# A change to a kernel

A Trainium2 kernel in raw Bass. Each change is traced through the code before it is run; then its result is given, and at the end why.

## The inputs

From the reference program:

~~~python
D_MODEL = 1024
BATCH = 1
SEQ = 256
DEPTH = 1
CONV_DIM = 512
CONV_WIDTH = 31
GLA_HEADS = 4
GLA_DK = 128
GLA_DV = 256
GLA_LOWRANK = 16
GLA_TAU = 16.0
GLA_CHUNK = 64
QK_DIM = GLA_HEADS * GLA_DK
V_DIM = GLA_HEADS * GLA_DV
N_BRANCH = 2
N_GROUPS = 4
EXPERTS_PER_GROUP = 8
N_EXPERTS = N_GROUPS * EXPERTS_PER_GROUP
TOP_K = 2
D_EXPERT = 512
EPS = 1e-6
N_MOD = 6
IN_SIZES = (2 * CONV_DIM, QK_DIM, QK_DIM, V_DIM, V_DIM, GLA_LOWRANK, N_BRANCH * D_MODEL)
IN_DIM = 2 * CONV_DIM + 2 * QK_DIM + 2 * V_DIM + GLA_LOWRANK + N_BRANCH * D_MODEL
ATTN_GROUPS = ((128, 1), (512, 4), (2048, 16))
N_ATTN_GROUPS = len(ATTN_GROUPS)
HEADS_PER_GROUP = 6
ATTN_HEADS = N_ATTN_GROUPS * HEADS_PER_GROUP
HEAD_DIM = 64
ATTN_WIDTH = ATTN_HEADS * HEAD_DIM
ATTN_OUT_WIDTH = HEADS_PER_GROUP * HEAD_DIM
REL_BUCKETS = 32
REL_MAX_DISTANCE = 2048
POOL_WINDOWS = (2, 4, 8, 16)
POOL_WIDTH = D_MODEL
POOL_GROUP = POOL_WIDTH // len(POOL_WINDOWS)
SSD_INNER = D_MODEL
SSD_HEAD_DIM = 64
def setup_inputs(seed=0):
    out = dict(first_inputs(seed))
    for name, value in second_inputs(seed + 1).items():
        if name != "x":
            out[name + "_2"] = value
    return out
def setup_inputs(seed=0):
    import zlib
    import numpy as np
    out = dict(_drawn_inputs(seed))
    spreads = {}
    factors = {'g_norm1': 3.339,
     'b_dw': 8.0,
     'g_conv_ln': 6.402,
     'b_conv_ln': 8.0,
     'b_conv_pw': 8.0,
     'b_a2': 8.0,
     'g_gla_norm': 6.684,
     'g_norm2': 2.878,
     'b_router_g': 8.0,
     'b_router_e': 8.0,
     'rel_bias_2': 7.733,
     'ln1_g_2': 3.582,
     'b_gate_2': 8.0,
     'ssd_conv_b_2': 4.74,
     'ssd_norm_w_2': 6.52,
     'ln2_g_2': 4.694,
     'ffn_conv_b_2': 4.837,
     'final_g_2': 25.873,
     'ssd_d_2': 49.206}
    for name, (base, spread) in spreads.items():
        noise = np.random.default_rng([zlib.crc32(name.encode()), seed]).standard_normal(out[name].shape)
        drawn = base * np.exp(spread * noise) if base else spread * noise
        out[name] = __import__('jax').numpy.asarray(drawn.astype(out[name].dtype))
    for name, factor in factors.items():
        out[name] = (out[name] * factor).astype(out[name].dtype)
    return out
~~~

## The kernel

This version passes the check below. Parts that the changes do not touch are left out, as marked.

~~~python
from contextlib import ExitStack
import concourse.bass as bass
from concourse import mybir
import numpy as np
F32 = mybir.dt.float32
F32R = mybir.dt.float32r
U32 = mybir.dt.uint32
ALU = mybir.AluOpType
ACT = mybir.ActivationFunctionType
AX = mybir.AxisListType.X
P = 128
S = 256
# ... lines 13 to 15 left out
NS = 3
# ... lines 17 to 24 left out
COLS = [("g_norm1", 8), ("g_norm2", 8), ("g_final", 8), ("c", 8), ("b_ada", 48), ("b_ada_f", 16),
        ("w_dw", 124), ("b_dw", 4), ("g_conv_ln", 4), ("b_conv_ln", 4), ("b_conv_pw", 8), ("g_gla_norm", 8),
        ("ln1_g_2", 8), ("b_gate_2", 24), ("pool_scale_2", 8), ("ssd_conv_w_2", 48), ("ssd_conv_b_2", 12),
# ... lines 28 to 34 stand in the diff
    at, out = 0, {}
    for name, n in table:
# ... lines 37 to 40 left out
CONST_AT, NCONST = spans(CONSTS + CONSTS1)
NCONST0 = spans(CONSTS)[1]
NCONST1 = spans(CONSTS1[:2])[1]
def constants():
    c = np.zeros((P, NCONST), np.float32)
    def put(name, v):
        at, n = CONST_AT[name]
        c[:v.shape[0], at:at + n] = v
# ... lines 49 to 62 left out
    put("invcnt", np.broadcast_to(np.concatenate([1.0 / np.minimum(t, w) for w in WINDOWS]), (P, 4 * S)))
# ... lines 64 to 68 left out
    for g, (w, dil) in enumerate(((128, 1), (512, 4), (2048, 16))):
        ok = (dist >= 0) & (dist <= w) & (dist % dil == 0)
        oh[bucket[ok], g, np.arange(384)[ok]] = 1.0
# ... lines 72 to 77 stand in the diff
    def __init__(self, name):
        self.name, self.sem, self.at, self.count = name, None, {}, 0
    def up(self, label=None, by=1):
        self.count += by
        self.at[label] = self.count
        return self.sem, by
    def __getitem__(self, label):
        return self.sem, self.at.get(label, 1)
    def now(self):
        return self.sem, self.count
# ... lines 88 to 100 left out
        self.slot = None
def build(nc, T, out, scratch):
    ctx = ExitStack()
    with ctx:
        signals = []
        def signal(name):
            signals.append(Signal(name))
            return signals[-1]
# ... lines 109 to 117 left out
        banks = [ctx.enter_context(nc.psum_tensor(f"bank{i}", [P, 512], F32)) for i in range(8)]
        def shaped(v, *shape):
            names = "abcd"[:len(shape)]
            return v.rearrange(f"p ({' '.join(names)}) -> p {' '.join(names)}", **dict(zip(names, shape)))
        def flat(v):
            names = "abcd"[:len(v.shape) - 1]
            return v.rearrange(f"p {' '.join(names)} -> p ({' '.join(names)})")
# ... lines 125 to 139 left out
        consts = buf(NCONST0)
# ... lines 141 to 148 left out
        cact = buf(8)
        rstd = buf(256)
        aacc_at = top[0]
        aacc = buf(1024, 2, 512)
        base = top[0]
        sq = shaped(flat(xT), 8, 256)
        consts1 = buf(NCONST1)
# ... lines 156 to 187 left out
        ada_slots = [flat(gates)[:, 0:SLOT], flat(gates)[:, SLOT:2 * SLOT], flat(St)[:, 0:SLOT], arena[:, q_at:q_at + SLOT]]
        ada_slots2 = [arena[:, q_at:q_at + SLOT], flat(v), flat(St)[:, 0:SLOT]]
        def const(name):
            at, n = CONST_AT[name]
            return consts[:, at:at + n] if at < NCONST0 else consts1[:, at - NCONST0:at - NCONST0 + n]
# ... lines 193 to 198 stand in the diff
        rtab, wa2 = col("rtab", 0, 18), col("w_a2", 0, 512)
        wr = shaped(col("w_r", 0, 288), 8, 36)
# ... lines 201 to 255 left out
        py = shaped(flat(p0)[:, 0:2048], 8, 256)
# ... lines 257 to 274 left out
        def add_load(name, src, kt, n):
            slot = len(loads) % NS
# ... lines 277 to 320 left out
        x_hi = [shaped(f[:, 0:2048], 8, 256) for f in fines]
        x_lo = [shaped(f[:, 2048:4096], 8, 256) for f in fines]
# ... lines 323 to 328 left out
        BEFORE = dict(og=("gates", 7), merged1=("gla_o", 3), py=("gate2", 3), ys=("w_b", 3), merged2=("w_c", 3), u3=("w_o", 3))
# ... lines 330 to 335 left out
        NW = len(wides)
# ... lines 337 to 340 left out
        def general_of(e0, i):
            n = 96 + 3 * e0 + i
            kt, cs = ((8, 512), (8, 512), (4, 1024))[i]
            return n % NW, shaped(wides[n % NW], kt, cs), n
        x_in, consts_in, cols_in, consts1_in, oh_in = (signal(n) for n in ("x_in", "consts_in", "cols_in", "consts1_in", "oh_in"))
        row_out, rep_out, toep_in = (signal(n) for n in ("bias_row_out", "bias_rows_out", "toep_in"))
        out_written = [signal(f"out_written{i}") for i in range(4)]
        ada_in = [signal(f"ada_in{i}") for i in range(4)]
# ... lines 349 to 356 stand in the diff
        route, gathered, hid_v, expert_v, general_v, moe_h = (signal(n) for n in (
            "routed", "gathered", "hidden_by_vector", "experts_by_vector", "general_by_vector", "moe_added"))
        dtx_v, biased, soft_v, pT_out, ya_v, dt_v, yaF_out, pooled, conv2_v, ssd_v, ssd_l, ssd_y, ssd_n, ffn_v, down_v, last_v = (
            signal(n) for n in (
# ... lines 361 to 368 stand in the diff
            "u_turned_out", "routed_by_scalar", "silu_of_experts", "send_turned_out", "hidden_turned_out", "experts_by_scalar",
            "general_by_scalar"))
# ... lines 371 to 380 stand in the diff
        late, scores2, p_turned, weighed, ya_turned, branch_out, ssd_t, ssd_y_made, down_done, u_turned2 = (signal(n) for n in (
            "late_columns", "scores2", "weights_turned", "weighed", "attention_turned", "branch_out", "ssd_products", "ssd_y_made",
            "down_products", "out_turned"))
        branch_v = signal("gated_branch")
        held = {}
        def bank_of(done, label):
            return banks[held.get((done.name, label), 0)]
        def lo_done(n, half):
            return (w_lo_v if pieces[n].low == "vector" else w_lo_g)[n, half]
        def out_of(name):
            return out_v if name in ON_VECTOR else out_a
        def ada_slot(f):
            if f < 8:
                return f % 4, ada_slots[f % 4], f - 4 if f >= 4 else None
# ... lines 395 to 402 stand in the diff
        LEVEL_PIECES = (3, 3, 2, 2, 2, 2, 2)
# ... lines 404 to 409 left out
        def tensor_program(e):
# ... lines 411 to 419 left out
            def misc(done, label):
                b = state["misc"][turn[0] % len(state["misc"])]
                turn[0] += 1
                return take(b, done, label)
            def make(half_at):
                p, half = pieces[half_at // 2], half_at % 2
# ... lines 426 to 434 left out
                for j in range(2 if p.name in ROWS else p.width // P):
                    for k in range(4):
                        kt = 4 * half + k
                        o = bank[:, j * 256:j * 256 + 256]
                        for i, (w, x) in enumerate(((hi, xh), (hi, xl), (lo, xh))):
                            start, stop = j + kt + i == 0, kt == KT - 1 and i == 2
                            if p.name in ROWS:
                                ins = e.matmul(o, x[:, kt, j * P:j * P + P], w[:, k, :], start=start, stop=stop,
                                               skip_group_check=True)
                            else:
                                ins = e.matmul(o, w[:, k, j * P:j * P + P], x[:, kt, :], start=start, stop=stop,
                                               skip_group_check=True)
                ins.then_inc(*products_of.up((p.n, half)))
            def advance(name, n):
                for _ in range(n):
                    assert pieces[state["split"] // 2].name == name, (pieces[state["split"] // 2].name, name)
                    for _ in range(2):
                        state["split"] += 1
                        flush(NU - 1)
            def flush(left=0):
# ... lines 455 to 468 stand in the diff
                bank = misc(rstd_a, i)
                e.wait_ge(*sq_a[i])
                for k in range(KT):
                    if k == 4:
                        e.wait_ge(*sq_v[i])
                    ins = e.matmul(bank[:, 0:256], ones, sq[:, k, :], start=k == 0, stop=k == KT - 1)
                ins.then_inc(*norm_sum.up(i))
            e.wait_ge(*consts_in[0])
            e.wait_ge(*x_in[0])
            for tc in range(2):
                for g in range(2):
                    bank = misc(h_in, (tc, g))
                    for j in range(4):
# ... lines 482 to 487 stand in the diff
            for g in range(3):
# ... lines 489 to 495 stand in the diff
            advance("k", 1)
            bank = misc(logit, "a1")
            e.wait_ge(*scaled_v[0, 6])
            e.wait_ge(*scaled_a[0, 7])
            for k in range(KT):
                ins = e.matmul(bank[0:16, 0:256], wa1[:, k, :], u[:, k, :], start=k == 0, stop=k == KT - 1)
            ins.then_inc(*small_made.up("a1"))
            for tc in range(2):
                bank = misc(logit, ("lg", tc))
                if tc == 0:
                    e.wait_ge(*logit["a1"])
# ... lines 507 to 515 stand in the diff
                for tc in range(2):
                    if hh == 0:
                        e.wait_ge(*logit["lg", tc])
                    if hh == tc == 0:
                        e.wait_ge(*consts1_in[0])
                    ins = e.matmul(bank[:, tc * P:tc * P + P], lgT[:, tc, hh * P:hh * P + P], u64, start=True, stop=True)
                ins.then_inc(*small_made.up(("cum", hh)))
# ... lines 523 to 526 left out
            for li in range(7):
# ... lines 528 to 530 left out
                else:
                    qs, ks = q, kk
                    e.wait_ge(*out_a["k", 1])
                for tc in range(2):
                    bank = misc(masked, ("ps", li, tc))
                    for hh in range(4):
# ... lines 537 to 542 stand in the diff
                    advance(name, 1)
                done += LEVEL_PIECES[li]
                if li == STATES_AT:
                    ke3 = shaped(ke, 4, 256)
                    e.wait_ge(*decay_v["kd"])
                    for tc in range(2):
                        bank = misc(kd_out, tc)
                        for hh in range(4):
                            ins = e.transpose(bank[:, hh * P:hh * P + P], ke3[:, hh, tc * P:tc * P + P], ident)
                        ins.then_inc(*kd_turned.up(tc))
                    e.wait_ge(*out_a["v", 3])
# ... lines 554 to 591 left out
            for tc in range(2):
                for g in range(2):
                    bank = misc(og_out, (tc, g))
                    for j in range(4):
                        m = 4 * g + j
                        ins = e.transpose(bank[:, j * P:j * P + P], on[:, tc, m * P:m * P + P], ident)
                    ins.then_inc(*on_turned.up((tc, g)))
            e.wait_ge(*act_on["conv"])
            for m0 in range(0, 8, 2):
                bank = misc(out_v, ("pw", m0))
                if m0 % 4 == 0:
                    e.wait_ge(*ring_in[load_at["pw", m0 // 4] % NS]["pw", m0 // 4])
                for j in range(2):
                    m = m0 + j
                    for k in range(4):
# ... lines 607 to 622 stand in the diff
            for tc in range(2):
# ... lines 624 to 628 left out
            for tc in range(2):
                for g in range(2):
                    bank = misc(uT_out, (tc, g))
# ... lines 632 to 653 left out
            for pair in range(16):
                i = pair % 2
                for wn in range(2):
                    bank = take(wn, (silu_a, hid_v)[wn], pair)
                    for th in range(2):
                        s, slot, n = wide_of(pair, 2 * wn + th)
# ... lines 660 to 662 left out
                        for k in range(4):
                            for x in range(2):
                                ins = e.matmul(bank[64 * x:64 * x + 64, :], xg[:, i, 4 * th + k, 64 * x:64 * x + 64],
                                               slot[:, x, k, :], start=th == 0 and k == 0, stop=th == 1 and k == 3,
                                               skip_group_check=True)
# ... lines 668 to 683 left out
                for th in range(2):
                    s, slot, n = wide_of(pair, 4 + th)
# ... lines 686 to 709 left out
            with e.If_ne(reg, 0):
# ... lines 711 to 724 left out
                for x in range(NE):
                    hb = x % 2
                    for wn in range(2):
                        s, slot, n = general_of(x, wn)
# ... lines 729 to 741 left out
                    s, slot, n = general_of(x, 2)
# ... lines 743 to 893 left out
            def outputs(n):
# ... lines 895 to 903 left out
                for j in range(4):
                    o = bank[64 * (j % 2):64 * (j % 2) + 64, (j // 2) * P:(j // 2) * P + P]
                    hd = h0 + j
                    ins = e.matmul(o, xT2[:, tc, hd * 64:hd * 64 + 64], Lbs[i][:, j * P:j * P + P], start=True, stop=not tc,
                                   skip_group_check=True)
                    if tc:
                        ins = e.matmul(o, S0[:, hd * 64:hd * 64 + 64], Cds[i][:, j * P:j * P + P], start=False, stop=True,
                                       skip_group_check=True)
# ... lines 912 to 970 left out
        def vector_program(e):
# ... lines 972 to 974 left out
            def ts(o, a, s_1, f1, s_2=None, f2=None):
                if f2 is None:
                    return e.tensor_scalar(o, a, s_1, None, f1)
                return e.tensor_scalar(o, a, s_1, s_2, f1, f2)
            def stt(o, a, s, b, f1, f2):
                return e.scalar_tensor_tensor(out=o, in0=a, scalar=s, in1=b, op0=f1, op1=f2)
# ... lines 981 to 1050 left out
            def advance(name, n):
                for _ in range(n):
                    p = pieces[state["split"] // 2]
                    assert p.name == name, (p.name, name)
                    for half in range(2):
                        at = state["split"]
                        if p.low == "vector":
                            hi, lo = (x[:, 0:4 * p.width] for x in w_parts[int(p.n >= PIECES1)][at % NU])
                            e.wait_ge(*w_hi_a[p.n, half])
                            tt(lo, flat(p.slot[:, 4 * half:4 * half + 4, :]), hi.bitcast(F32), ALU.subtract).then_inc(
                                *w_lo_v.up((p.n, half)))
                        state["split"] += 1
                        flush(NU - 1)
            def flush(left=0):
                while state["split"] - state["made"] > left:
                    made(state["made"])
                    state["made"] += 1
            def x_low(name, src, g):
                at = slice(4 * g, 4 * g + 4)
# ... lines 1070 to 1094 stand in the diff
                    e.wait_ge(*cols_in[0])
                tt(mod[:, m0:m0 + n], banks[7][:, m0:m0 + n], bias, ALU.add).then_inc(*mod_out.up(i))
            def gain(i, g, sc):
                e.wait_ge(*mod_out[i])
                stt(am[:, 8 * i:8 * i + 8], mod[:, sc:sc + 8], 1.0, col(g, 0, 8), ALU.add, ALU.mult).then_inc(*mod_out.up(f"am{i}"))
            def norm_rows(i, x):
                tt(sq[:, 4:8, :], x[:, 4:8, :], x[:, 4:8, :], ALU.mult).then_inc(*sq_v.up(i))
            def norm_apply(i, x):
                e.wait_ge(*rstd_a[i])
                e.reciprocal(rstd, rstd).then_inc(*normed.up((i, "r")))
                e.wait_ge(*normed[i, "r"])
                for g in range(2):
                    tt(sq[:, 4 * g:4 * g + 4, :], x[:, 4 * g:4 * g + 4, :], repeat(rstd, 4), ALU.mult).then_inc(*normed.up((i, g)))
            def norm_scale(i, scale_col, shift_col, o, split=None):
                for k in range(0, KT, 2):
                    if k % 4 == 0:
                        e.wait_ge(*normed[i, k // 4])
                    if shift_col:
                        ins = ts(o[:, k, :], sq[:, k, :], scale_col(k), ALU.mult, shift_col(k), ALU.add)
                    else:
                        ins = ts(o[:, k, :], sq[:, k, :], scale_col(k), ALU.mult)
                    ins.then_inc(*scaled_v.up((i, k)))
                    if split and k % 4 == 2:
                        x_low(split, o, k // 4)
            for tc in range(2):
                for g in range(2):
# ... lines 1121 to 1133 stand in the diff
            e.wait_ge(*mod_out["am0"])
            norm_scale(0, lambda k: am[:, k:k + 1], lambda k: mod[:, k:k + 1], u, "u1")
            advance("q", 1)
            advance("k", 1)
            e.wait_ge(*fills["a1"])
            e.wait_ge(*small_made["a1"])
            e.tensor_copy(a1[0:16, :], bank_of(logit, "a1")[0:16, 0:256]).then_inc(*logit.up("a1"))
            e.wait_ge(*rep_out[0])
            for tc in range(2):
                e.wait_ge(*small_made["lg", tc])
                e.tensor_copy(lgT[:, tc, :], bank_of(logit, ("lg", tc))[:, :]).then_inc(*logit.up("copy"))
            e.wait_ge(*logit["copy"])
            stt(lx, lgT, -1.0, lgT, ALU.mult, ALU.max).then_inc(*logit.up("abs"))
            e.wait_ge(*softplus["ln"])
            for tc in range(2):
# ... lines 1149 to 1159 stand in the diff
            fill = ["a"] * 2 + ["r"] * 4 + ["v"] * 4 + ["gates"] * 8
            e.wait_ge(*out_a["gt", 1])
# ... lines 1162 to 1189 left out
            for li in range(7):
# ... lines 1191 to 1202 left out
                for tc in range(2):
                    e.wait_ge(*scores[li, tc])
                    ps = shaped(bank_of(masked, ("ps", li, tc))[:, :], 4, P)
                    if li == 0:
                        tt(attn[:, tc, :, :], ps, mk, ALU.mult).then_inc(*masked.up(("ps", li, tc)))
                    else:
                        if li > 1:
# ... lines 1210 to 1216 stand in the diff
                if li == STATES_AT:
                    e.wait_ge(*decay_a["qb"])
                    tt(flat(qb), qf, e1, ALU.mult).then_inc(*decay_v.up("qb"))
                    b3 = shaped(bf, 16, 64)
                    e.wait_ge(*decay_a["r2", 5])
                    tt(shaped(dq, 16, 64), b3, b3[:, :, 63:64].to_broadcast([P, 16, 64]), ALU.subtract).then_inc(*decay_v.up("dlast"))
                    e.wait_ge(*decay_a["kd"])
                    e.wait_ge(*scores[5, 1])
# ... lines 1225 to 1304 left out
            for tc in range(2):
# ... lines 1306 to 1309 left out
                ex, sel, tmp = t[:, 12:16], t[:, 16:24], t[:, 24:56]
# ... lines 1311 to 1649 left out
        def scalar_program(e):
            state = dict(split=0, made=0)
            def act(o, i, f, bias=0.0, scale=1.0):
                return e.activation(o, i, f, bias=bias, scale=scale)
# ... lines 1654 to 1700 left out
            def advance(name, n):
                for _ in range(n):
                    p = pieces[state["split"] // 2]
                    assert p.name == name, (p.name, name)
                    e.wait_ge(*ring_in[load_at[name, p.i] % NS][name, p.i])
                    for half in range(2):
                        at = state["split"]
                        if at // 2 < PIECES1:
                            if at >= NU:
                                e.wait_ge(*products_of[(at - NU) // 2, at % 2])
                        elif at < 2 * PIECES1 + NU:
                            e.wait_ge(*sent[15])
                        else:
                            e.wait_ge(*products_of[(at - NU) // 2, at % 2])
                        hi = w_parts[int(p.n >= PIECES1)][at % NU][0][:, 0:4 * p.width]
                        act(hi, flat(p.slot[:, 4 * half:4 * half + 4, :]), ACT.Copy).then_inc(*w_hi_a.up((p.n, half)))
                        state["split"] += 1
                        flush(NU - 1)
            def flush(left=0):
                while state["split"] - state["made"] > left:
                    made(state["made"])
                    state["made"] += 1
            def x_high(name, src, g):
                if name in BEFORE:
                    prior, i = BEFORE[name]
                    e.wait_ge(*products_of[at_piece[prior, i], g])
                at = slice(4 * g, 4 * g + 4)
                act(x_hi[int(at_piece[FIRST[name], 0] >= PIECES1)][:, at, :], src[:, at, :], ACT.Copy).then_inc(*x_hi_a.up((name, g)))
            def norm_rows(i, x):
                act(sq[:, 0:4, :], x[:, 0:4, :], ACT.Square).then_inc(*sq_a.up(i))
                e.wait_ge(*norm_sum[i])
                act(rstd, bank_of(rstd_a, i)[:, 0:256], ACT.Sqrt, bias=eps, scale=1.0 / D).then_inc(*rstd_a.up(i))
            def norm_scale(i, scale_col, shift_col, o, split=None):
                for k in range(1, KT, 2):
                    if k % 4 == 1:
                        e.wait_ge(*normed[i, k // 4])
                    act(o[:, k, :], sq[:, k, :], ACT.Identity, scale=scale_col(k), bias=shift_col(k) if shift_col else 0.0).then_inc(
                        *scaled_a.up((i, k)))
                    if split and k % 4 == 3:
# ... lines 1740 to 1754 stand in the diff
            norm_rows(0, h)
            for g in range(3):
                e.wait_ge(*rep_made[g])
                act(rep[0:6, g, :], bank_of(rep_on, g)[0:6, 0:384], ACT.Copy).then_inc(*rep_on.up(g))
            e.wait_ge(*rep_on[2])
            e.dma_start(bass.AP(scratch.tensor, P * rows, [[384, 6], [6 * 384, 3], [1, 384]]), rep[0:6, :, :]).then_inc(
                *row_out.up(0, 16))
# ... lines 1762 to 1768 stand in the diff
            act(lx, lx, ACT.Exp, scale=-1.0).then_inc(*softplus.up("exp"))
# ... lines 1770 to 1777 left out
            def decays(li):
# ... lines 1779 to 1781 left out
                act(e1, dq, ACT.Relu, scale=-1.0).then_inc(*decay_a.up(("r1", li)))
# ... lines 1783 to 1786 left out
                act(e1, e1, ACT.Exp, scale=-1.0).then_inc(*decay_a.up(("e1", li)))
                e.wait_ge(*decay_a["r2", li])
                act(e2, e2, ACT.Exp, scale=-1.0).then_inc(*decay_a.up(("e2", li)))
            decays(0)
            for li in range(7):
# ... lines 1792 to 1798 stand in the diff
                if li == STATES_AT:
# ... lines 1800 to 1803 left out
                    act(e2, dq, ACT.Exp, scale=-1.0).then_inc(*decay_a.up("kd"))
                    act(dec, b3[:, :, 63], ACT.Exp).then_inc(*decay_a.up("dec"))
                    for tc in range(2):
                        e.wait_ge(*kd_turned[tc])
                        act(kdT[:, tc, :, :], shaped(bank_of(kd_out, tc)[:, :], 4, P), ACT.Copy).then_inc(*kd_out.up(tc))
# ... lines 1809 to 1811 left out
            for tc in range(2):
                for g in range(2):
                    e.wait_ge(*o_made[tc, g])
                    for j in range(2):
                        i = tc * 4 + 2 * g + j
                        if i:
                            e.wait_ge(*o_sq.now())
                        else:
                            e.wait_ge(*attn_g[6, 1])
                        e.activation(junk, bank_of(o_norm, (tc, g))[:, j * 256:j * 256 + 256], ACT.Square, bias=0.0, scale=1.0,
                                     accum_out=ss[:, i:i + 1]).then_inc(*o_sq.up(i))
            e.wait_ge(*o_sq[7])
# ... lines 1824 to 1830 stand in the diff
            ins.then_inc(*act_on.up("conv"))
            e.wait_ge(*out_a["r", 3])
            for g in range(2):
                act(r[:, 4 * g:4 * g + 4, :], r[:, 4 * g:4 * g + 4, :], ACT.Silu).then_inc(*act_on.up(("r", g)))
# ... lines 1835 to 1862 stand in the diff
                    act(uT[:, tc, 512 * g:512 * g + 512], bank_of(uT_out, (tc, g))[:, :], ACT.Copy).then_inc(*uT_out.up((tc, g)))
            for tc in range(2):
                t = rt[:, 128 * tc:128 * tc + 128]
                e.wait_ge(*route["ex", tc])
                e.activation(t[:, 12:16], t[:, 12:16], ACT.Exp, bias=0.0, scale=1.0, accum_out=t[:, 1:2]).then_inc(*route_a.up(("ex", tc)))
# ... lines 1868 to 1945 left out
            for g in range(4):
                e.wait_ge(*branch_out["pool", g])
                for j in range(2):
                    ins = act(py[:, 2 * g + j, :], bank_of(py_out, g)[:, j * 256:j * 256 + 256], ACT.Copy,
                              scale=col("pool_scale_2", 2 * g + j))
# ... lines 1951 to 2036 left out
        def gpsimd_program(e):
            state = dict(split=0)
            def advance(name, n):
                for _ in range(n):
                    p = pieces[state["split"] // 2]
                    assert p.name == name, (p.name, name)
                    for half in range(2):
                        if p.low == "gpsimd":
                            hi, lo = (x[:, 0:4 * p.width] for x in w_parts[int(p.n >= PIECES1)][state["split"] % NU])
                            e.wait_ge(*w_hi_a[p.n, half])
# ... lines 2047 to 2068 stand in the diff
            advance("q", 1)
            e.memset(a1[0:17, :], 1.0).then_inc(*fills.up("a1"))
            advance("q", 1)
            advance("k", 2)
            e.memset(zp[:, :, 0:30], 0.0).then_inc(*fills.up("zp"))
# ... lines 2074 to 2078 left out
            for li in range(7):
                for tc in range(2):
                    if li:
                        e.wait_ge(*masked["ps", li, tc])
                        if li > 1:
                            e.wait_ge(*attn_g[li - 1, tc])
                        e.tensor_tensor(attn[:, tc, :, :], attn[:, tc, :, :], shaped(tmp2[tc], 4, P), ALU.add).then_inc(
                            *attn_g.up((li, tc)))
# ... lines 2087 to 2100 stand in the diff
            advance("q2", 5)
            advance("k2", 5)
# ... lines 2103 to 2109 left out
            e.memset(p2[:, :, 0:8], 0.0).then_inc(*fills.up("p12"))
            e.memset(xb[:, :, 0:3], 0.0).then_inc(*fills.up("xb"))
# ... lines 2112 to 2122 left out
            for i in range(11):
                at = 2 * (i % 4)
                if i < 2:
                    e.wait_ge(*down_hi["x", i])
                    e.tensor_tensor(x_lo[1][:, at:at + 2, :], hidF[:, 2 * i:2 * i + 2, :], x_hi[1][:, at:at + 2, :].bitcast(F32),
                                    ALU.subtract).then_inc(*down_g.up(("x", i)))
# ... lines 2129 to 2131 left out
                e.tensor_tensor(lo, w_down[i][:, 1, :], hi.bitcast(F32), ALU.subtract).then_inc(*down_g.up(("w", n)))
        def sync_program(e):
            def ada(j):
# ... lines 2135 to 2141 stand in the diff
            def load(name, n=1):
                for i in range(n):
                    label = (name, first[name]) if name in first else name
                    at = load_at[label]
                    prior = at - NS
                    if prior >= 0 and not LOADS1 <= at < LOADS1 + NS:
                        kind = names[prior]
                        if kind in at_piece:
                            e.wait_ge(*lo_done(at_piece[kind], 1))
                        elif kind[0] == "down":
                            e.wait_ge(*down_v["w", 2 * kind[1]])
                            e.wait_ge(*down_g["w", 2 * kind[1] + 1])
                        else:
                            e.wait_ge(*fp32_done(kind))
                    elif prior >= 0:
                        e.wait_ge(*sent[15])
                    slot, src = loads[at]
                    e.dma_start(slot, src).then_inc(*ring_in[at % NS].up(label, 16))
                    if name in first:
                        first[name] += 1
            names = list(load_at)
            first = {n[0]: 0 for n in names if isinstance(n, tuple)}
            def fp32_done(kind):
# ... lines 2165 to 2168 left out
                if kind[0] == "pw":
                    return conv_out[4 * kind[1] + 2]
                return branch_out["w_a", 4 * kind[1] + 2]
            e.dma_start(xT, T["x"].rearrange("o (t p) d -> p (o t) d", p=P)).then_inc(*x_in.up(0, 16))
            e.dma_start(consts, T["consts"][:, 0:NCONST0]).then_inc(*consts_in.up(0, 16))
# ... lines 2174 to 2184 stand in the diff
            ada(5)
            load("gt", 1)
            ada(6)
            load("a", 2)
            ada(7)
            load("r", 3)
            ada(8)
            load("r", 1)
            load("v", 2)
            ada(9)
            load("v", 2)
# ... lines 2196 to 2207 stand in the diff
                s, slot, n = wide_of(pair, i)
                src = (w1v, w1v, w3v, w3v, w2v, w2v)[i]
                kt = 4 if i < 4 else 2
                if n >= NW:
                    prior, pi = (n - NW) // 6, (n - NW) % 6
                    e.wait_ge(*(up_made[prior, pi] if pi < 4 else down_made[prior, pi - 4]))
# ... lines 2214 to 2220 stand in the diff
                    e.dma_start(slot[:, x, :, :], src[pair, :, x, kt * (i % 2):kt * (i % 2) + kt, :]).then_inc(
                        *wide_in[s].up(n, 16))
# ... lines 2223 to 2228 left out
            with e.If_ne(reg, 0):
                e.wait_ge(*sent[15])
                for x in range(NE):
                    for i, name in enumerate(("w1", "w3", "w2")):
                        s, slot, n = general_of(x, i)
# ... lines 2234 to 2314 left out
def kernel(**inputs):
# ... lines 2316 to 2321 left out
    T, feed = {}, {}
    for n, a in arrays.items():
        feed["in_" + n] = a
        T[n] = nc.dram_tensor("in_" + n, a.shape, F32, kind="ExternalInput").ap()
# ... lines 2326 to 2330 left out
~~~

## The check

Each version is built for the chip and then run in the instruction-level simulator with its race detector on. The run must end, and the outputs must be finite and agree with the reference within bounds. A version can fail by a data race, a semaphore race, a deadlock, NaN or inf, wrong values, a read of memory that it has not written, or a refusal by the build. The simulator fills memory that was never written with NaN and refuses most reads of bytes that still belong to an earlier tile.

## Change 1, to the kernel above

~~~diff
--- before.py
+++ after.py
@@ -28,7 +28,7 @@
         ("ssd_d_2", 8), ("ssd_norm_w_2", 8), ("ln2_g_2", 8), ("ffn_conv_w_2", 132), ("ffn_conv_b_2", 44),
         ("final_g_2", 8), ("router_b", 36), ("dt_bias", 16), ("a_log", 16), ("eps", 1), ("rtab", 18), ("w_a2", 512),
         ("w_a1", 128), ("w_dt", 128), ("w_r", 288)]
-CONSTS = [("ident", 128), ("ones", 128), ("u128", 128), ("before", 128), ("invcnt", 4 * 256), ("iota", 64)]
+CONSTS = [("ident", 128), ("ones", 128), ("u128", 128), ("before", 128), ("invcnt", 4 * 256), ("iota", 64), ("sel", 1)]
 CONSTS1 = [("u64", 128), ("masks", 7 * 128), ("oh", 3 * 384)]
 CAP = 64
 def spans(table):
@@ -72,6 +72,7 @@
         oh[32, g, ~ok] = -1e30
     put("oh", oh.reshape(33, -1))
     put("before", (i[:, None] < i[None, :]) * 1.0)
+    put("sel", (i % 32 == 0)[:, None] * 1.0)
     put("iota", np.broadcast_to(np.arange(64), (P, 64)))
     return c
 class Signal:
@@ -193,6 +194,7 @@
         ident, ones, u128, before = (const(n) for n in ("ident", "ones", "u128", "before"))
         invcnt = shaped(const("invcnt"), 4, 256)
         iota = const("iota")
+        sel = const("sel")
         eps = col("eps")
         u64 = const("u64")
         masks = shaped(const("masks"), 7, 128)
@@ -349,8 +351,8 @@
         ring_in = [signal(f"ring_in{i}") for i in range(NS)]
         wide_in = [signal(f"wide_in{i}") for i in range(NW)]
         general_in = [signal(f"general_in{i}") for i in range(NW)]
-        h_in, ada_sum, normed, scaled_v, x_lo_v, w_lo_v, out_v = (signal(n) for n in (
-            "h_in", "ada_sum", "normed", "scaled_by_vector", "x_lo", "w_lo_by_vector", "pieces_out_by_vector"))
+        h_in, ada_row_v, normed, scaled_v, x_lo_v, w_lo_v, out_v = (signal(n) for n in (
+            "h_in", "ada_rows_by_vector", "normed", "scaled_by_vector", "x_lo", "w_lo_by_vector", "pieces_out_by_vector"))
         sq_v, mod_out, logit, cum, decay_v, masked, states_out, conv, lnorm_v, o_norm, og_out = (signal(n) for n in (
             "squared_by_vector", "mod_out", "decay_logits", "cumulated", "decay_by_vector", "masked", "states_out", "conv_taps",
             "layer_norm_by_vector", "o_normed", "o_gated"))
@@ -361,8 +363,8 @@
                 "dt_in", "scores_biased", "maxima", "weights_turned_out", "attention_out", "dt_by_vector", "attention_turned_out",
                 "pooled", "conv2_by_vector", "ssd_in_by_vector", "ssd_decay_by_vector", "ssd_out", "ssd_normed", "ffn_conv",
                 "down_x_lo_by_vector", "ends_by_vector"))
-        cact_on, ada_prod, sq_a, rstd_a, scaled_a, x_hi_a, w_hi_a, out_a = (signal(n) for n in (
-            "cact", "ada_products", "squared_by_scalar", "rms", "scaled_by_scalar", "x_hi", "w_hi", "pieces_out_by_scalar"))
+        cact_on, ada_row_a, sq_a, rstd_a, scaled_a, x_hi_a, w_hi_a, out_a = (signal(n) for n in (
+            "cact", "ada_rows_by_scalar", "squared_by_scalar", "rms", "scaled_by_scalar", "x_hi", "w_hi", "pieces_out_by_scalar"))
         rep_on, softplus, decay_a, kd_out, lnorm_a, o_sq, act_on = (signal(n) for n in (
             "bias_rows", "softplus", "decay_by_scalar", "kd_turned_out", "layer_norm_by_scalar", "o_squared", "activated"))
         uT_out, route_a, silu_a, send_out, hidT_out, expert_a, general_a = (signal(n) for n in (
@@ -371,10 +373,10 @@
         gate_sig, exps, dt_a, py_out, xc_on, ssd_a, ssd_e, ssd_q, ffn_a, down_hi = (signal(n) for n in (
             "gates_on", "weights", "dt_by_scalar", "py_out", "xc_on", "ssd_in_by_scalar", "ssd_decay_by_scalar", "ssd_squared",
             "ffn_silu", "down_x_hi"))
-        fills, ada_sum_g, w_lo_g, attn_g, down_g = (signal(n) for n in (
-            "fills", "ada_sum_by_gpsimd", "w_lo_by_gpsimd", "attn_added", "down_x_lo_by_gpsimd"))
-        x_turned, norm_sum, ada_mod, rep_made, products_of, small_made, scores, kd_turned, states, ln_sum, o_made, on_turned, conv_out = (
-            signal(n) for n in ("x_turned", "norm_sum", "ada_mod", "bias_rows_made", "products", "decay_in", "scores", "kd_turned",
+        fills, w_lo_g, attn_g, down_g = (signal(n) for n in (
+            "fills", "w_lo_by_gpsimd", "attn_added", "down_x_lo_by_gpsimd"))
+        x_turned, norm_sum, ada_sum, ada_mod, rep_made, products_of, small_made, scores, kd_turned, states, ln_sum, o_made, on_turned, conv_out = (
+            signal(n) for n in ("x_turned", "norm_sum", "ada_sum", "ada_mod", "bias_rows_made", "products", "decay_in", "scores", "kd_turned",
                                 "states", "layer_norm_sum", "o_made", "o_turned", "conv_out"))
         router, u_turned, gather, up_made, send_turned, hid_turned, down_made, sent, general_t = (signal(n) for n in (
             "router", "u_turned", "gather", "expert_up", "send_turned", "hidden_turned", "expert_down", "sent", "general_products"))
@@ -395,8 +397,8 @@
             if f < 20:
                 return (f - 8) % 3, ada_slots[(f - 8) % 3], f - 3 if f >= 11 else f - 4
             return (f - 20) % 3, ada_slots2[(f - 20) % 3], f - 3 if f >= 23 else None
-        def ada_done(f):
-            return (ada_sum if f < 20 else ada_sum_g)[f // 2, f % 2]
+        def ada_row(j):
+            return ada_row_v if j < 10 else ada_row_a
         def ada_source(f):
             w, c0 = (T["w_ada"][0], 512 * (f // 2)) if f < 24 else (T["w_ada_f"], 512 * (f // 2 - 12))
             return w[512 * (f % 2):512 * (f % 2) + 512, c0:c0 + 512].rearrange("(t p) n -> p t n", p=P)
@@ -455,14 +457,27 @@
                 while state["split"] - state["made"] > left:
                     make(state["made"])
                     state["made"] += 1
+            def ada_sums(j):
+                bank = misc(ada_row(j), j)
+                for f in (2 * j, 2 * j + 1):
+                    s, mem, _ = ada_slot(f)
+                    slot = shaped(mem, 4, 512)
+                    e.wait_ge(*ada_in[s][f])
+                    if f == 0:
+                        e.wait_ge(*cact_on[0])
+                    for k in range(4):
+                        kt = 4 * (f % 2) + k
+                        ins = e.matmul(bank[32 * k:32 * k + 32, :], cact[:, kt:kt + 1].to_broadcast([P, 32]), slot[:, k, :],
+                                       start=f % 2 == 0, stop=f % 2 == 1, skip_group_check=True)
+                    ins.then_inc(*ada_sum.up(f))
             def ada_to_mod(j):
-                e.wait_ge(*ada_done(2 * j + 1))
+                e.wait_ge(*ada_row(j)[j])
                 if j == 4:
                     e.wait_ge(*mod_out[0])
                 if j == 10:
                     e.wait_ge(*mod_out[1])
                 for m in range(4):
-                    ins = e.matmul(banks[7][:, 4 * j + m:4 * j + m + 1], aacc[:, j % 2, m * P:m * P + P], ones[:, 0:1],
+                    ins = e.matmul(banks[7][:, 4 * j + m:4 * j + m + 1], aacc[:, j % 2, m * P:m * P + P], sel,
                                    start=True, stop=True)
                 ins.then_inc(*ada_mod.up(j))
             def norm(i):
@@ -482,6 +497,8 @@
                         ins = e.transpose(bank[:, j * P:j * P + P], xT[:, tc, (4 * g + j) * P:(4 * g + j + 1) * P], ident)
                     ins.then_inc(*x_turned.up((tc, g)))
             norm(0)
+            ada_sums(0)
+            ada_sums(1)
             ada_to_mod(0)
             e.wait_ge(*cols_in[0])
             e.wait_ge(*oh_in[0])
@@ -489,7 +506,9 @@
                 bank = misc(rep_on, g)
                 e.matmul(bank[0:6, 0:384], rtab[0:33, 6 * g:6 * g + 6], oh[0:33, g, :], start=True,
                          stop=True).then_inc(*rep_made.up(g))
+            ada_sums(2)
             ada_to_mod(1)
+            ada_sums(3)
             ada_to_mod(2)
             ada_to_mod(3)
             advance("q", 2)
@@ -507,9 +526,12 @@
                 e.matmul(bank[:, :], a1[0:17, tc * P:tc * P + P], wa2[0:17, :], start=True, stop=True).then_inc(
                     *small_made.up(("lg", tc)))
             advance("k", 1)
+            ada_sums(4)
             advance("gt", 1)
+            ada_sums(5)
             ada_to_mod(4)
             advance("gt", 1)
+            ada_sums(6)
             ada_to_mod(5)
             for hh in range(4):
                 bank = misc(cum, hh)
@@ -537,6 +559,8 @@
                         ins = e.matmul(bank[:, hh * P:hh * P + P], ks[:, hh, tc * P:tc * P + P], qs[:, hh, tc * P:tc * P + P],
                                        start=True, stop=True)
                     ins.then_inc(*scores.up((li, tc)))
+                if li < 3:
+                    ada_sums(7 + li)
                 if li < 4:
                     ada_to_mod(6 + li)
                 for name in fill[done:done + LEVEL_PIECES[li]]:
@@ -607,16 +631,23 @@
                         ins = e.matmul(bank[:, j * 256:j * 256 + 256], w_pw[m // 4][:, k, (m % 4) * P:(m % 4) * P + P],
                                        sig[:, k, :], start=k == 0, stop=k == 3)
                 ins.then_inc(*conv_out.up(m0))
+            ada_sums(10)
+            advance("gla_o", 2)
+            ada_sums(11)
             ada_to_mod(10)
-            advance("gla_o", 3)
+            advance("gla_o", 2)
+            flush()
+            ada_sums(12)
             ada_to_mod(11)
-            advance("gla_o", 1)
-            flush()
-            advance("w_out", 4)
-            flush()
+            advance("w_out", 2)
+            ada_sums(13)
             ada_to_mod(12)
+            advance("w_out", 2)
+            flush()
+            ada_sums(14)
             ada_to_mod(13)
             norm(1)
+            ada_sums(15)
             bank = misc(route, "logits")
             e.wait_ge(*scaled_v[1, 6])
             e.wait_ge(*scaled_a[1, 7])
@@ -1070,25 +1101,11 @@
                 ph = int(at_piece[FIRST[name], 0] >= PIECES1)
                 e.wait_ge(*x_hi_a[name, g])
                 tt(x_lo[ph][:, at, :], src[:, at, :], x_hi[ph][:, at, :].bitcast(F32), ALU.subtract).then_inc(*x_lo_v.up((name, g)))
-            def sum_ada(j):
-                o = aacc[:, j % 2, :]
-                for half in range(2):
-                    f = 2 * j + half
-                    s, mem, _ = ada_slot(f)
-                    slot = shaped(mem, 4, 512)
-                    e.wait_ge(*ada_in[s][f])
-                    if f == 0:
-                        e.wait_ge(*cact_on[0])
-                    for k in range(4):
-                        cc = cact[:, 4 * half + k:4 * half + k + 1]
-                        if half == k == 0:
-                            if j >= 2:
-                                e.wait_ge(*ada_mod[j - 2])
-                            ins = ts(o, slot[:, k, :], cc, ALU.mult)
-                        else:
-                            e.wait_ge(*ada_sum.now())
-                            ins = stt(o, slot[:, k, :], cc, o, ALU.mult, ALU.add)
-                        ins.then_inc(*ada_sum.up((j, half) if k == 3 else None))
+            def rows_ada(j):
+                e.wait_ge(*ada_sum[2 * j + 1])
+                if j >= 2:
+                    e.wait_ge(*ada_mod[j - 2])
+                e.tensor_copy(aacc[:, j % 2, :], bank_of(ada_row_v, j)[:, :]).then_inc(*ada_row_v.up(j))
             def mod_of(i, m0, n, bias):
                 e.wait_ge(*ada_mod[(m0 + n) // 4 - 1])
                 if i == 0:
@@ -1121,13 +1138,13 @@
                     e.wait_ge(*x_turned[tc, g])
                     e.tensor_copy(h[:, 4 * g:4 * g + 4, tc * P:tc * P + P], shaped(bank_of(h_in, (tc, g))[:, :], 4, P)).then_inc(
                         *h_in.up((tc, g)))
-            sum_ada(0)
             e.wait_ge(*h_in[1, 1])
             norm_rows(0, h)
-            sum_ada(1)
+            rows_ada(0)
+            rows_ada(1)
             norm_apply(0, h)
-            sum_ada(2)
-            sum_ada(3)
+            rows_ada(2)
+            rows_ada(3)
             advance("q", 1)
             mod_of(0, 0, 16, col("b_ada", 0, 16))
             gain(0, "g_norm1", 8)
@@ -1149,11 +1166,11 @@
                 stt(lgT[:, tc, :], bank_of(logit, ("lg", tc))[:, :], 0.0, lx[:, tc, :], ALU.min, ALU.subtract).then_inc(
                     *logit.up(("lg", tc)))
             advance("k", 1)
-            sum_ada(4)
+            rows_ada(4)
             advance("gt", 1)
-            sum_ada(5)
+            rows_ada(5)
             advance("gt", 1)
-            sum_ada(6)
+            rows_ada(6)
             for hh in range(4):
                 e.wait_ge(*small_made["cum", hh])
                 e.tensor_copy(bcs[:, hh, :], bank_of(cum, hh)[:, 0:256]).then_inc(*cum.up(hh))
@@ -1210,7 +1227,7 @@
                             e.wait_ge(*attn_g[li - 1, tc])
                         tt(shaped(tmp2[tc], 4, P), ps, mk, ALU.mult).then_inc(*masked.up(("ps", li, tc)))
                 if li < 3:
-                    sum_ada(7 + li)
+                    rows_ada(7 + li)
                 for name in fill[done:done + LEVEL_PIECES[li]]:
                     advance(name, 1)
                 done += LEVEL_PIECES[li]
@@ -1740,15 +1757,10 @@
                         e.wait_ge(*scaled_v[i, k - 1])
                         e.wait_ge(*scaled_a[i, k])
                         x_high(split, o, k // 4)
-            def products_ada(j):
-                for half in range(2):
-                    f = 2 * j + half
-                    s, mem, _ = ada_slot(f)
-                    slot = shaped(mem, 4, 512)
-                    e.wait_ge(*ada_in[s][f])
-                    for k in range(4):
-                        ins = act(slot[:, k, :], slot[:, k, :], ACT.Copy, scale=cact[:, 4 * half + k:4 * half + k + 1])
-                    ins.then_inc(*ada_prod.up(f))
+            def rows_ada(j):
+                e.wait_ge(*ada_sum[2 * j + 1])
+                e.wait_ge(*ada_mod[j - 2])
+                act(aacc[:, j % 2, :], bank_of(ada_row_a, j)[:, :], ACT.Copy).then_inc(*ada_row_a.up(j))
             e.wait_ge(*cols_in[0])
             act(cact, col("c", 0, 8), ACT.Silu).then_inc(*cact_on.up(0))
             e.wait_ge(*h_in[1, 1])
@@ -1762,7 +1774,7 @@
             advance("q", 1)
             e.wait_ge(*mod_out["am0"])
             norm_scale(0, lambda k: am[:, k:k + 1], lambda k: mod[:, k:k + 1], u, "u1")
-            e.wait_ge(*ada_sum[3, 1])
+            e.wait_ge(*ada_sum[7])
             advance("q", 1)
             advance("k", 1)
             e.wait_ge(*logit["abs"])
@@ -1792,7 +1804,7 @@
                 if li < 5:
                     decays(li + 1)
                 if li == 3:
-                    e.wait_ge(*ada_sum[9, 1])
+                    e.wait_ge(*ada_sum[19])
                 for name in fill[done:done + LEVEL_PIECES[li]]:
                     advance(name, 1)
                 done += LEVEL_PIECES[li]
@@ -1824,7 +1836,6 @@
             act(rs, ss, ACT.Sqrt, bias=eps, scale=1.0 / 256).then_inc(*o_sq.up("rs"))
             e.wait_ge(*ln_sum["var"])
             act(mu, banks[0][:, 0:256], ACT.Sqrt, bias=eps, scale=1.0 / 512).then_inc(*lnorm_a.up("rstd"))
-            products_ada(10)
             e.wait_ge(*lnorm_v["scaled"])
             for m in range(4):
                 ins = act(sig[:, m, :], cacc[:, m, :], ACT.Silu, scale=col("g_conv_ln", m), bias=col("b_conv_ln", m))
@@ -1835,28 +1846,30 @@
             e.wait_ge(*out_a["gates", 7])
             for g in range(4):
                 act(gates[:, 4 * g:4 * g + 4, :], gates[:, 4 * g:4 * g + 4, :], ACT.Sigmoid).then_inc(*act_on.up(("gates", g)))
-            products_ada(11)
             advance("gla_o", 1)
             for g in range(2):
                 e.wait_ge(*og_out[1, g])
                 x_high("og", r, g)
             advance("gla_o", 2)
-            products_ada(12)
+            rows_ada(10)
             advance("gla_o", 1)
+            rows_ada(11)
             flush()
             advance("w_out", 1)
             for g in range(2):
                 e.wait_ge(*out_v["gla_o", 2 * g + 1])
                 x_high("merged1", gates, g)
-            advance("w_out", 3)
-            flush()
-            products_ada(13)
-            products_ada(14)
+            rows_ada(12)
+            advance("w_out", 1)
+            rows_ada(13)
+            advance("w_out", 2)
+            flush()
+            rows_ada(14)
             e.wait_ge(*out_v["w_out", 1])
             norm_rows(1, h)
             e.wait_ge(*mod_out["am1"])
             norm_scale(1, lambda k: am[:, 8 + k:9 + k], lambda k: mod[:, 24 + k:25 + k], u)
-            products_ada(15)
+            rows_ada(15)
             for tc in range(2):
                 for g in range(2):
                     e.wait_ge(*u_turned[tc, g])
@@ -2047,22 +2060,6 @@
                             e.tensor_tensor(lo, flat(p.slot[:, 4 * half:4 * half + 4, :]), hi.bitcast(F32), ALU.subtract).then_inc(
                                 *w_lo_g.up((p.n, half)))
                         state["split"] += 1
-            def sum_ada(j):
-                o = aacc[:, j % 2, :]
-                for half in range(2):
-                    f = 2 * j + half
-                    slot = shaped(ada_slot(f)[1], 4, 512)
-                    e.wait_ge(*ada_prod[f])
-                    e.tensor_tensor(slot[:, 0:2, :], slot[:, 0:2, :], slot[:, 2:4, :], ALU.add).then_inc(*ada_sum_g.up())
-                    if half:
-                        e.wait_ge(*ada_sum_g.now())
-                        e.tensor_tensor(slot[:, 0, :], slot[:, 0, :], slot[:, 1, :], ALU.add).then_inc(*ada_sum_g.up())
-                        e.wait_ge(*ada_sum_g.now())
-                        e.tensor_tensor(o, o, slot[:, 0, :], ALU.add).then_inc(*ada_sum_g.up((j, half)))
-                    else:
-                        e.wait_ge(*ada_sum_g.now())
-                        e.wait_ge(*ada_mod[j - 2])
-                        e.tensor_tensor(o, slot[:, 0, :], slot[:, 1, :], ALU.add).then_inc(*ada_sum_g.up((j, half)))
             e.wait_ge(*row_out[0])
             e.dma_start(bass.AP(scratch.tensor, 0, [[rows, P], [1, rows]]),
                         bass.AP(scratch.tensor, P * rows, [[0, P], [1, rows]])).then_inc(*rep_out.up(0, 16))
@@ -2087,14 +2084,8 @@
                 for name in fill[done:done + LEVEL_PIECES[li]]:
                     advance(name, 1)
                 done += LEVEL_PIECES[li]
-            sum_ada(10)
-            sum_ada(11)
             advance("gla_o", 4)
-            sum_ada(12)
             advance("w_out", 4)
-            sum_ada(13)
-            sum_ada(14)
-            sum_ada(15)
             e.wait_ge(*sent[15])
             e.wait_ge(*scaled_v[3, 6])
             e.memset(p0[:, :, 0:8], 0.0).then_inc(*fills.up("p0"))
@@ -2135,7 +2126,7 @@
                 for f in (2 * j, 2 * j + 1):
                     s, mem, prior = ada_slot(f)
                     if prior is not None:
-                        e.wait_ge(*ada_done(prior))
+                        e.wait_ge(*ada_sum[prior])
                     elif f >= 20:
                         e.wait_ge(*o_sq[7])
                     e.dma_start(shaped(mem, 4, 512), ada_source(f)).then_inc(*ada_in[s].up(f, 16))
@@ -2174,11 +2165,11 @@
             e.dma_start(cols, T["cols"]).then_inc(*cols_in.up(0, 16))
             ada(0)
             ada(1)
+            e.dma_start(flat(v)[:, 0:1152], T["consts"][:, NCONST0 + NCONST1:NCONST]).then_inc(*oh_in.up(0, 16))
             ada(2)
-            e.dma_start(consts1, T["consts"][:, NCONST0:NCONST0 + NCONST1]).then_inc(*consts1_in.up(0, 16))
-            e.dma_start(flat(v)[:, 0:1152], T["consts"][:, NCONST0 + NCONST1:NCONST]).then_inc(*oh_in.up(0, 16))
             ada(3)
             load("q", 2)
+            e.dma_start(consts1, T["consts"][:, NCONST0:NCONST0 + NCONST1]).then_inc(*consts1_in.up(0, 16))
             load("k", 2)
             ada(4)
             load("gt", 1)
@@ -2196,12 +2187,13 @@
             load("gates", 8)
             ada(10)
             load("pw", 2)
+            load("gla_o", 2)
             ada(11)
-            load("gla_o", 3)
+            load("gla_o", 2)
             ada(12)
-            load("gla_o", 1)
-            load("w_out", 4)
+            load("w_out", 2)
             ada(13)
+            load("w_out", 2)
             ada(14)
             ada(15)
             def expert(pair, i):
@@ -2214,7 +2206,7 @@
                 elif s < 4:
                     e.wait_ge(*out_v["w_out", 3])
                 else:
-                    e.wait_ge(*ada_sum_g[15, 1])
+                    e.wait_ge(*ada_sum[31])
                     e.wait_ge(*scaled_v[1, 6])
                     e.wait_ge(*scaled_a[1, 7])
                 for x in range(2):
~~~

### Trace

1. Hunks in order:
- `CONSTS` gains `("sel", 1)`: NCONST0 grows by one column, and `consts` by 4 bytes.
- `put("sel", ...)` and `sel = const("sel")`: ones on partitions 0, 32, 64, 96.
- Signals: `ada_row_v`, `ada_row_a` and a PE-side `ada_sum` replace the vector, scalar and gpsimd ones. `ada_done` becomes `ada_row(j)`.
- Tensor: new `ada_sums(j)` writes a misc bank. `ada_to_mod` waits on the row copy and multiplies by `sel`. The calls are placed among norm, `q`, `gt`, levels, `gla_o`, `w_out`.
- Vector: `sum_ada` becomes `rows_ada` for j = 0..9 (PSUM to `aacc`).
- Scalar: `products_ada` becomes `rows_ada` for j = 10..15, in new places. Two guards become `ada_sum[7]` and `ada_sum[19]`.
- Gpsimd: `sum_ada` and its six calls go.
- Sync: slot waits use `ada_sum`; `oh`, `consts1`, `gla_o`, `w_out` loads move; the expert wait becomes `ada_sum[31]`.

2. Arithmetic of `ada_sums`. For f even, k = 0..3, the output is `bank[32 * k:32 * k + 32, :]`, [32, 512] fp32, one bank. The stationary is `cact[:, kt:kt+1].to_broadcast([P, 32])`, the moving operand [128, 512]. Does `start=True` four times in one bank spoil a neighbour? The Trainium skill's PSUM page states that a first matmul clears bits only in its bank and the quadrants it writes; the four k lie in four quadrants. The odd f accumulates. Quadrant k holds tiles k and k+4 in each of 32 equal rows; `sel` takes one row per quadrant, so the product with `aacc` sums all eight. Values are right.

3. `sel` data. It ends `CONSTS` at column 128*4 + 1024 + 64 = 1600, so NCONST0 = 1601. `at < NCONST0` sends it to `consts`, and the DMA reads `0:NCONST0`. Tensor waits `consts_in[0]` before the transposes. The later offsets derive from NCONST0. The arena growth is 4 bytes; its total is not printed.

4. Start-up order. Tensor: `ada_sums(0)`, `ada_sums(1)`, `ada_to_mod(0)`, bias rows, `ada_sums(2)`, `ada_to_mod(1)`, `ada_sums(3)`. Vector: `rows_ada(0)`, `(1)`, `norm_apply`, `(2)`, `(3)`. `rows_ada(2)` needs `ada_mod[0]`, which precedes `ada_sums(2)`; `rows_ada(3)` needs `ada_mod[1]`, which precedes `ada_sums(3)`. f = 4 loads after `ada_sum[0]`. No cycle appears.

5. `aacc` halves. `rows_ada(j)` waits `ada_mod[j - 2]`, the last reader of `aacc[:, j % 2]`. `ada_to_mod(j)` waits `ada_row(j)[j]`. For j = 10 the scalar waits `ada_mod[8]`, made at level 2. Ordered.

6. Slots. Could a `q` output overwrite slot 3, at `q_at`, while PE reads f = 7? Vector passes `rows_ada(3)`, which waits `ada_sum[7]`, and scalar has the explicit wait. For `gates` and `St`, vector's `rows_ada(9)` waits `ada_sum[19]` and scalar waits it at li 3; the `gates` pieces begin at fill index 10, which is li 3, behind that wait. The later slots 20..22 still wait `o_sq[7]`.

7. Level loop. At li = 0 tensor runs `ada_sums(7)` then `ada_to_mod(6)`; vector's `rows_ada(7)` needs `ada_mod[5]`, already issued. li = 1 and li = 2 repeat with (8, 7) and (9, 8). At li = 3 only `ada_to_mod(9)` remains, and `rows_ada(9)` ran at li 2. Sync's `ada(8)` stands behind `load("r", 3)`, whose priors are split in li 0. Progress holds.

8. The `gla_o` section, where the scalar now feeds the PE. Tensor: `ada_sums(10)`, `advance("gla_o", 2)`, `ada_sums(11)`, `ada_to_mod(10)`. Scalar: `advance("gla_o", 1)`, `x_high`, `advance("gla_o", 2)`, `rows_ada(10)`. So `ada_row_a[10]` comes only after three pieces, six halves, are split on scalar, while PE waits for it after two pieces. Can scalar finish the third piece with PE stopped there?

Number the `gla_o` halves 0..5. Scalar's wait is `products_of[(at - NU) // 2, at % 2]`, so half 5 needs the product of half 5 - NU. The other branch waits `sent[15]`, which belongs to the later experts, so this section must be in the first branch. PE's `advance` ends each half with `flush(NU - 1)`: after four halves it has made the halves below 4 - (NU - 1) = 5 - NU. Half 5 - NU itself is the first one not made.

9. Does an earlier flush change this? Scalar waits `out_a["gates", 7]` before `gla_o`, so earlier pieces are already made; only halves 0 and up matter. With NU = 2: PE has made 0, 1, 2; scalar's half 5 needs half 3. With NU = 4: PE has made half 0; scalar needs half 1. With NU of 6 or more, 5 - NU is negative and the wait is met. The label's `at % 2` beside `(at - NU) // 2` names half at - NU only for an even NU. NU's line is left out. Both scalar and vector split just one piece before the operand exists (`advance("q", 1)` then `norm_scale`; `advance("w_out", 1)` then `x_high`), which points to a short ring; that is an inference.

10. Could another engine break the cycle? Half 3 (or 1) is made only by a later tensor `advance`, issued after `ada_to_mod(10)` in PE's program. `ada_row_a[10]` is incremented only by scalar's `rows_ada(10)`. Vector's and gpsimd's splits do not increment `products_of`. So PE waits for scalar and scalar for PE. Before the change `ada_to_mod(10)` depended on `products_ada(10)`, which stood before every `gla_o` split; that slack is gone.

11. The remaining places. `ada_to_mod(11)` comes after four pieces and a `flush()`, so scalar's fourth piece is met. `rows_ada(12)` follows one `w_out` piece and `ada_to_mod(12)` follows two, so scalar is behind PE there. Sync: f = 23 waits `ada_sum[20]`, f = 27 waits `ada_sum[24]`, f = 31 waits `ada_sum[28]`, each made earlier on PE. `ada_sum[31]` covers the expert slot's PE reads.

12. Weighing. Arithmetic, PSUM flags and slot reuse hold. The one fault found is the cross-wait of step 8: if NU is 2 or 4 it is met on every schedule, since both programs are fixed in order. Only a ring of six halves or more would avoid it. The forecast is that tensor stops at `ada_to_mod(10)` and scalar at the second half of the third `gla_o` piece.

Verdict before the run: it deadlocks (chance of passing: 17 in 100).

### Result

The version deadlocked.

~~~text
DeadlockException: Deadlock detected!
simulate(): machine quiescent with 18 timeline(s) still parked — deadlock:
  core 0 I-1014: parked on SemWait { wait: SyncWait { sync_type: semaphore, id: 230, ant_name: Some("sent"), wait_mode: sem_ge_imm, wait_value: Some(16), wait_reg: None }, receive_overhead_ns: 8 }
  core 0 I-1516: parked on SemWait { wait: SyncWait { sync_type: semaphore, id: 214, ant_name: Some("products"), wait_mode: sem_ge_imm, wait_value: Some(50), wait_reg: None }, receive_overhead_ns: 8 }
  core 0 I-165: parked on SemWait { wait: SyncWait { sync_type: semaphore, id: 138, ant_name: Some("w_lo_by_vector"), wait_mode: sem_ge_imm, wait_value: Some(8), wait_reg: None }, receive_overhead_ns: 0 }
  core 0 I-3295: parked on SemWait { wait: SyncWait { sync_type: semaphore, id: 214, ant_name: Some("products"), wait_mode: sem_ge_imm, wait_value: Some(50), wait_reg: None }, receive_overhead_ns: 7 }
[cut]
~~~

## Trying a fix

Step 8's cross-wait. 24 pieces precede `gla_o`, so "products" at 50 is `gla_o` half 1: exactly what half 5 needs with NU = 4. `rows_ada(10)` must precede scalar's third piece; moving it preserves the tensor order, and `ada_sum[21]` is already available there.

~~~diff
--- before.py
+++ after.py
@@ -1851,7 +1851,7 @@
                 e.wait_ge(*og_out[1, g])
                 x_high("og", r, g)
+            advance("gla_o", 1)
+            rows_ada(10)
             advance("gla_o", 2)
-            rows_ada(10)
-            advance("gla_o", 1)
             rows_ada(11)
             flush()
~~~

Scalar reaches `rows_ada(10)` after halves 0 to 3, which need only products of `gates`. Tensor then passes `ada_to_mod(10)` and makes the later halves. Rows 11 to 14 keep their order and find their sums made earlier on tensor. No count or space changes. The remaining risk is a race or a wait in left-out lines, such as the misc banks or the last `ada_to_mod` calls, hidden so far by the deadlock. Chance of passing: 77 in 100.

The patched version passed the check.

The run confirms the cure: `ada_to_mod(10)` now finds its row, and the version passed, though not on a chip. No order is added beyond the move; scalar splits the third `gla_o` piece after the row copy instead of before it. One word is too strong: "must precede scalar's third piece". Placing `ada_to_mod(10)` after a third tensor piece would also break the cycle. No other printed place needs mending.

## Why change 1 failed

A copy that another engine waits for has to stand no further ahead in the ring than that engine has gone before its wait, plus the slack that the ring depth and `flush(NU - 1)` leave. The rule comes from the code. `products_ada(10)` before every `gla_o` split gave that slack until the change. On a chip the same waits would never be met, a hang by the Trainium skill's page on debugging hangs (not run).

The trace in hindsight. Step 8 decided it, with the flush count; step 9 had the ring depth of 4 among its cases, and the deadlock settles the open doubt there: the ring is not six halves or more. One slip: step 7 says of `load("r", 3)`, "whose priors are split in li 0". With NS = 3 and loads in the printed call order, the first r's prior is the second gt piece and the other two priors are the two a pieces; all three are split before the level loop, none in li 0. The conclusion there is untouched. Step 9 rested on NU's left-out line and on an inferred short ring. Step 11 named no second fault, and the patched version showed none.

To carry over. When an intermediate copy moves to an engine that also feeds a ring of split pieces, count in both programs how many pieces precede the copy and how many precede the wait for it, and compare the lead with the ring's depth and the consumer's flush lag.
